# A change to a kernel

A Trainium2 kernel in Tile. Each change is traced through the code before it is run; then its result is given, and at the end why.

## The inputs

From the reference program:

~~~python
D_MODEL = 2048
BATCH = 1
SEQ = 256
DEPTH = 1
HEAD_DIM = 128
N_ATTN_HEADS = 8
ATTN_WIDTH = N_ATTN_HEADS * HEAD_DIM
CONV_CHANNELS = D_MODEL - ATTN_WIDTH
CONV_GROUPS = 8
MIX_WIDTH = ATTN_WIDTH + CONV_CHANNELS
IN_COLS = 3 * ATTN_WIDTH + 2 * CONV_CHANNELS
MOBA_BLOCK = 256
MOBA_TOPK = 3
Q_CHUNK = 64
CONV_WIDTH = 31
D_FF = 4 * D_MODEL
RMS_EPS = 1e-6
LN_EPS = 1e-5
kernel_name = 'hybrid_moba_conformer_layer'
_drawn_inputs = setup_inputs
def setup_inputs(seed: int = 0) -> dict:
    key = jax.random.key(seed)
    ks = jax.random.split(key, 14)
    f32 = jnp.float32
    def nrm(k, shape, scale):
        return jax.random.normal(k, shape, f32) * scale
    def gain(k, shape):
        return 1.0 + 0.02 * jax.random.normal(k, shape, f32)
    return {
        'x': nrm(ks[0], (BATCH, SEQ, D_MODEL), 1.0),
        'g_mix_pre': gain(ks[1], (DEPTH, D_MODEL)),
        'w_in': nrm(ks[2], (DEPTH, D_MODEL, IN_COLS), D_MODEL ** -0.5),
        'b_glu': nrm(ks[3], (DEPTH, 2 * CONV_CHANNELS), 0.02),
        'w_dw': nrm(ks[4], (DEPTH, CONV_WIDTH, CONV_CHANNELS), CONV_WIDTH ** -0.5),
        'b_dw': nrm(ks[5], (DEPTH, CONV_CHANNELS), 0.02),
        'ln_conv_g': gain(ks[6], (DEPTH, CONV_CHANNELS)),
        'ln_conv_b': nrm(ks[7], (DEPTH, CONV_CHANNELS), 0.02),
        'w_out': nrm(ks[8], (DEPTH, MIX_WIDTH, D_MODEL), MIX_WIDTH ** -0.5),
        'g_mix_post': gain(ks[9], (DEPTH, D_MODEL)),
        'g_ffn_pre': gain(ks[10], (DEPTH, D_MODEL)),
        'w_ff1': nrm(ks[11], (DEPTH, D_MODEL, D_FF), D_MODEL ** -0.5),
        'w_ff2': nrm(ks[12], (DEPTH, D_FF, D_MODEL), D_FF ** -0.5),
        'g_ffn_post': gain(ks[13], (DEPTH, D_MODEL)),
    }
def setup_inputs(seed=0):
    import zlib
    import numpy as np
    out = dict(_drawn_inputs(seed))
    spreads = {}
    factors = {'g_mix_pre': 3.007,
     'b_glu': 3.7,
     'ln_conv_g': 12.554,
     'ln_conv_b': 13.633,
     'g_mix_post': 3.733,
     'g_ffn_pre': 13.565,
     'g_ffn_post': 17.232,
     'b_dw': 5.899}
    for name, (base, spread) in spreads.items():
        noise = np.random.default_rng([zlib.crc32(name.encode()), seed]).standard_normal(out[name].shape)
        drawn = base * np.exp(spread * noise) if base else spread * noise
        out[name] = __import__('jax').numpy.asarray(drawn.astype(out[name].dtype))
    for name, factor in factors.items():
        out[name] = (out[name] * factor).astype(out[name].dtype)
    return out
~~~

## The kernel

This version passes the check below.

~~~python
from collections import deque
from contextlib import ExitStack
from functools import partial
import concourse.bass as bass
import concourse.tile as tile
from concourse import mybir
from concourse.masks import make_identity
from concourse._compat import with_exitstack
F32 = mybir.dt.float32
F32R = mybir.dt.float32r
BF16 = mybir.dt.bfloat16
AF = mybir.ActivationFunctionType
ALU = mybir.AluOpType
AX = mybir.AxisListType
P = 128
S = 256
NT = S // P
D = 2048
KD = D // P
AW = 1024
NH = 8
HD = 128
CC = 1024
GC = CC // P
CW = 31
PAD = CW - 1
FF = 8192
G = 512
CH = 1024
RMS_EPS = 1e-6
LN_EPS = 1e-5
MASKED = -1e36
@with_exitstack
def tile_hybrid_layer(
    ctx: ExitStack,
    tc: tile.TileContext,
    x: bass.AP,
    xt: bass.AP,
    vecs: bass.AP,
    weights: bass.AP,
    g_mix_post: bass.AP,
    g_ffn_post: bass.AP,
    out: bass.AP,
):
    nc = tc.nc
    x2, out2 = x[0], out[0]
    const = ctx.enter_context(tc.tile_pool(name="const", bufs=1))
    wpool = ctx.enter_context(tc.tile_pool(name="wpool", bufs=1))
    apool = ctx.enter_context(tc.tile_pool(name="apool", bufs=1))
    stat = ctx.enter_context(tc.tile_pool(name="stat", bufs=2))
    pmain = ctx.enter_context(tc.tile_pool(name="pmain", bufs=2, space=bass.MemoryType.PSUM))
    paux = ctx.enter_context(tc.tile_pool(name="paux", bufs=4, space=bass.MemoryType.PSUM))
    ones = const.tile([P, P], F32, name="ones")
    nc.vector.memset(ones, 1.0)
    eps4 = const.tile([P, 1], F32, name="eps4")
    nc.vector.memset(eps4, 4.0 * RMS_EPS)
    warm = const.tile([P, 1], F32, name="warm")
    nc.scalar.activation(warm, eps4, AF.Sigmoid)
    ph2 = None
    def aux(name):
        return paux.tile([P, G], F32, tag="aux", name=name)
    for _ in range(WARM):
        nc.tensor.matmul(aux("warm")[:, :P], ones, ones, start=True, stop=True)
    def acc():
        return pmain.tile([P, 2, G], F32, tag="mm", name="mm")
    due = {}
    fillers = deque()
    rate, credit = [RATE[0]], [0]
    clock = [0]
    def later(n, fn, *args):
        due.setdefault(clock[0] + n, deque()).append((fn, args))
    def tick():
        clock[0] += 1
        for fn, args in due.pop(clock[0], ()):
            fn(*args)
        credit[0] = min(credit[0] + rate[0], len(fillers))
        while credit[0] >= 1:
            credit[0] -= 1
            fillers.popleft()()
    low_engines = [(nc.vector,)]
    chunks = [0]
    words = [0]
    def load_raw(nk, width):
        n = nk * width
        chunk, at = divmod(words[0], CH)
        words[0] += n
        raw = wpool.tile([P, CH], F32, tag="raw", name="raw", bufs=RAW_BUFS)
        tc.keep_in_program_order(nc.sync.dma_start(raw[:, :n], weights[chunk, :, at:at + n]))
        return raw[:, :n]
    def load_w(nk, width):
        n = nk * width
        def view(t):
            return t[:, :n].rearrange("p (k c) -> p k c", k=nk)
        raw = load_raw(nk, width)
        hi = wpool.tile([P, CH], F32R, tag="whi", name="whi", bufs=SPLIT_BUFS)
        lo = wpool.tile([P, CH], F32R, tag="wlo", name="wlo", bufs=SPLIT_BUFS)
        nc.scalar.activation(hi[:, :n], raw, AF.Copy)
        chunks[0] += 1
        low_engines[0][chunks[0] % len(low_engines[0])].tensor_sub(lo[:, :n], raw, hi[:, :n].bitcast(F32))
        return view(hi), view(lo)
    def mm_rows(ps, a, ak, t, wh, wl, nk, first, last, pin=False):
        tok = slice(t * P, (t + 1) * P)
        for j in range(nk):
            h, l = a[:, ak + j, 0, tok], a[:, ak + j, 1, tok]
            m = nc.tensor.matmul(ps, h, wh[:, j, :], start=first and j == 0, stop=False)
            if pin and j == 0:
                tc.keep_in_program_order(m)
            nc.tensor.matmul(ps, h, wl[:, j, :], start=False, stop=False)
            nc.tensor.matmul(ps, l, wh[:, j, :], start=False, stop=last and j == nk - 1)
    def group_rows(a, ak0, nk, stagger=0, on_first=None, during=(), on_half=None):
        ps = acc()
        pt = [ps[:, t, :] for t in range(NT)]
        if on_half:
            pt[1] = [aux("half")[:, :S] for _ in range(2)]
        elif stagger:
            pt[1] = acc()[:, 1, :]
        def second(half, ak, wh, wl, first, last):
            cs = slice(half * S, (half + 1) * S)
            mm_rows(pt[1][half], a, ak, 1, wh[:, :, cs], wl[:, :, cs], 2, first, last)
        held = []
        for k in range(0, nk, 2):
            wh, wl = load_w(2, G)
            first, last = k == 0, k == nk - 2
            mm_rows(pt[0], a, ak0 + k, 0, wh, wl, 2, first, last)
            if k >= nk - 2 * stagger:
                held.append((ak0 + k, wh, wl, first, last))
            elif on_half:
                for half in range(2):
                    second(half, ak0 + k, wh, wl, first, last)
            else:
                mm_rows(pt[1], a, ak0 + k, 1, wh, wl, 2, first, last)
            if not (last and held):
                tick()
        if held:
            on_first(pt[0])
        if on_half:
            for half in range(2):
                for args in held:
                    second(half, *args)
                on_half(half, pt[1][half])
        elif held:
            for n, (ak, wh, wl, first, last) in enumerate(held):
                mm_rows(pt[1], a, ak, 1, wh, wl, 2, first, last, pin=True)
                if n < len(during):
                    during[n]()
                tick()
        return pt[1] if stagger else ps
    def mm_cols(ps, a, ak, wh, wl, nk, first, last, tok=slice(0, S), low=True, pin=False):
        for j in range(nk):
            for b in range(2):
                o = ps[:, b, :].rearrange("p (h s) -> p h s", h=2)
                cs = slice(b * P, (b + 1) * P)
                st, en = first and j == 0, last and j == nk - 1
                def with_low():
                    if low:
                        nc.tensor.matmul(o[:, 0, :], wl[:, j, cs], a[:, ak + j, 0, :],
                                         start=False, stop=False)
                if en:
                    with_low()
                m = nc.tensor.matmul(o[:, :, tok], wh[:, j, cs], a[:, ak + j, :, tok], start=st, stop=en)
                if pin and j == 0 and b == 0:
                    tc.keep_in_program_order(m)
                if not en:
                    with_low()
    def group_cols(a):
        ps = acc()
        for c in range(KD // 4):
            mm_cols(ps, a, 4 * c, *load_w(4, 2 * P), 4, c == 0, c == KD // 4 - 1)
            tick()
        return ps
    def mm_words(ps, a, ak, nk, first, last):
        w = load_raw(nk, 2 * P).rearrange("p (k c) -> p k c", k=nk)
        for j in range(nk):
            for b in range(2):
                nc.tensor.matmul(ps[:, b, :S], w[:, j, b * P:(b + 1) * P], a[:, ak + j, :],
                                 start=first and j == 0, stop=last and j == nk - 1)
    def group_words(a):
        ps = acc()
        for c in range(KD // 4):
            mm_words(ps, a, 4 * c, 4, c == 0, c == KD // 4 - 1)
            tick()
        return ps[:, :, :S]
    def first_cols(a, during, done):
        ps, held = (acc(), acc()), []
        per = KD // 4
        for n in range(2 * per):
            g, c = divmod(n, per)
            args = (ps[g], a, 4 * c, *load_w(4, 2 * P), 4, c == 0, c == per - 1)
            if n < len(during):
                mm_cols(*args[:-1], False, tok=slice(0, P), low=False)
                during[n]()
                held.append(args)
            if n < len(during) - 1:
                continue
            for args in (held if n < len(during) else (args,)):
                if n < len(during):
                    mm_cols(*args[:-2], False, args[-1], tok=slice(P, S), pin=True)
                else:
                    mm_cols(*args)
                if args[0] is ps[0] and args[-1]:
                    done(ps[0])
                tick()
        return ps[1]
    def merged(pool, ps, z=None, scale=1.0):
        tb = pool.tile([P, 2, S], F32, tag="tb", name="tb", bufs=2)
        nc.scalar.activation(tb, ps[:, :, S:], AF.Copy, scale=scale)
        if z is None:
            z = pool.tile([P, 2, S], F32, tag="z", name="z", bufs=4 if pool is ph2 else 2)
        nc.vector.scalar_tensor_tensor(z, ps[:, :, :S], scale, tb, op0=ALU.mult, op1=ALU.add)
        return z
    def over(a, n):
        return a[:, None, :].to_broadcast([P, n, S])
    def rsqrt_row(ss, prev4, name):
        v4 = stat.tile([P, 1], F32, name=f"v4_{name}")
        nc.vector.tensor_scalar(v4, ss, -4.0 / D, prev4, op0=ALU.mult, op1=ALU.subtract)
        y = stat.tile([P, 1], F32, name=f"y_{name}")
        nc.scalar.activation(y, ss, AF.Sqrt, scale=4.0 / D, bias=prev4)
        nc.vector.reciprocal(y, y)
        t = stat.tile([P, 1], F32, name=f"t_{name}")
        nc.vector.tensor_scalar(t, v4, y, y, op0=ALU.mult, op1=ALU.mult)
        r = stat.tile([P, 1], F32, name=f"r_{name}")
        nc.vector.tensor_scalar(r, t, 3.0, y, op0=ALU.add, op1=ALU.mult)
        return r
    def sums_before(cols, n, name):
        s = stat.tile([P, 1], F32, name=f"sb_{name}")
        nc.vector.reduce_sum(s, cols[:, :n], axis=AX.X)
        p4 = stat.tile([P, 1], F32, name=f"p4_{name}")
        nc.vector.tensor_scalar(p4, s, 4.0 / D, 4.0 * RMS_EPS, op0=ALU.mult, op1=ALU.add)
        return p4
    def square_sum(dst, src):
        junk = stat.tile([P, G], BF16, name="junk", bufs=1)
        nc.scalar.activation(junk[:, :src.shape[-1]], src, AF.Square, accum_out=dst)
    def token_rows(rs, dst):
        p = aux("prow")
        for t in range(NT):
            nc.tensor.transpose(p[:, t * P:(t + 1) * P], rs[t].to_broadcast([P, P]), ident)
        nc.vector.tensor_copy(dst, p[:, :S])
    cols = const.tile([P, NVEC], F32, name="cols")
    ident = const.tile([P, P], F32, name="ident")
    make_identity(nc, ident)
    def col(name, j):
        return cols[:, VEC_AT[name] + j:VEC_AT[name] + j + 1]
    def tap_col(g, k):
        return col("taps", g * CW + k)
    last_hi = [None]
    def high(dst, kb, src, gain, tok):
        last_hi[0] = nc.scalar.activation(dst[:, kb, 0, tok], src, AF.Copy, scale=gain)
    def low(dst, kb, src, gain, tok):
        nc.vector.scalar_tensor_tensor(dst[:, kb, 1, tok], src, gain,
                                       dst[:, kb, 0, tok].bitcast(F32),
                                       op0=ALU.mult, op1=ALU.subtract)
    xa = apool.tile([P, KD, 2, S], F32R, tag="a", name="xa")
    p1 = ExitStack()
    ph1 = p1.enter_context(tc.tile_pool(name="ph1", bufs=1))
    xg = ph1.tile([P, KD, S], F32, tag="ma", name="xg")
    def x_piece(k0, nk):
        at, to = KD + k0 * S if k0 else 0, KD + (k0 + nk) * S
        tc.keep_in_program_order(nc.sync.dma_start(xraw[:, at:to], xt[:, at:to]))
        v = xraw[:, to - nk * S:to].rearrange("p (k s) -> p k s", k=nk)
        for j in range(nk):
            nc.vector.tensor_scalar_mul(xg[:, k0 + j, :], v[:, j, :], xraw[:, k0 + j:k0 + j + 1])
        sq = ph1.tile([P, 4, S], F32, tag=("v", "pT")[k0 // 4 % 2], name="xsq", bufs=2)
        nc.gpsimd.tensor_mul(sq[:, :nk, :], v, v)
        n = nk
        while n > 1:
            n //= 2
            nc.gpsimd.tensor_add(sq[:, :n, :], sq[:, :n, :], sq[:, n:2 * n, :])
        if k0:
            nc.gpsimd.tensor_add(totx, totx, sq[:, 0, :])
        else:
            nc.gpsimd.tensor_copy(totx, sq[:, 0, :])
    Rx = const.tile([P, S], F32, name="Rx")
    r_x = []
    def lnt(name):
        return ph1.tile([P, S], F32, tag="lnt", name=name, bufs=4)
    totx = lnt("totx")
    def x_columns():
        p = aux("pss")
        for t in range(NT):
            nc.tensor.matmul(p[:, t:t + 1], totx[:, t * P:(t + 1) * P], ones[:, :1], start=True, stop=True)
        for t in range(NT):
            ss = stat.tile([P, 1], F32, name="ssx")
            nc.vector.tensor_copy(ss, p[:, t:t + 1])
            r_x.append(rsqrt_row(ss, eps4, f"x{t}"))
    dist = const.tile([P, 3 * P], F32, name="dist")
    def distances():
        for n, at in ((1, 0), (2, P)):
            tc.keep_in_program_order(
                nc.gpsimd.iota(dist[:, at:at + n * P], pattern=[[1, n * P]], base=-at,
                               channel_multiplier=-1, allow_small_or_imprecise_dtypes=True))
        dmask = ph1.tile([P, 3 * P], F32, tag="sc", name="dmask", bufs=2)
        nc.gpsimd.tensor_scalar(dmask, dist, 0.0, MASKED, op0=ALU.is_gt, op1=ALU.mult)
        nc.gpsimd.tensor_add(dist, dist, dmask)
    def first_groups():
        ps = (acc(), acc())
        z = [ph1.tile([P, 2, S], F32, tag="z", name="z", bufs=2) for _ in range(2)]
        k = 0
        for nk in FIRST:
            x_piece(k, nk)
            for g in range(2):
                mm_words(ps[g], xg, k, nk, k == 0, k + nk == KD)
                tick()
                if k + nk == KD:
                    nc.scalar.activation(z[g], ps[g][:, :, :S], AF.Copy)
            k += nk
        return z
    def split(dst, kb, n, src):
        hi = dst[:, kb:kb + n, 0, :]
        nc.scalar.activation(hi, src, AF.Copy)
        nc.vector.tensor_sub(dst[:, kb:kb + n, 1, :], src, hi.bitcast(F32))
    def split_x():
        token_rows(r_x, Rx)
        for k in range(0, KD, 4):
            xn = ph1.tile([P, 4, S], F32, tag="v", name="xn", bufs=2)
            nc.vector.tensor_mul(xn, xg[:, k:k + 4, :], over(Rx, 4))
            split(xa, k, 4, xn)
    def tap_work(g):
        yp = []
        def first():
            yp.append(aux("yp").rearrange("p (b s) -> p b s", b=2))
            for b in range(2):
                nc.scalar.activation(yp[0][:, b, :], hpad[:, g + b, :S], AF.Identity,
                                     scale=tap_col(g + b, 0), bias=col("bdw", g + b))
        def tap(b, k):
            nc.vector.scalar_tensor_tensor(yp[0][:, b, :], hpad[:, g + b, k:k + S], tap_col(g + b, k),
                                           yp[0][:, b, :], op0=ALU.mult, op1=ALU.add)
        def done():
            nc.scalar.activation(y[:, g:g + 2, :], yp[0], AF.Copy)
        fillers.insert(max(0, len(fillers) - AHEAD), first)
        fillers.extend(partial(tap, b, k) for b in range(2) for k in range(1, CW))
        fillers.append(done)
    def gate_out(z, g):
        sig = ph1.tile([P, 2, S], F32, tag="sig", name="sig")
        for b in range(2):
            nc.scalar.activation(sig[:, b, :], z[:, b, :], AF.Sigmoid, bias=col("bglu", GC + g + b))
        return sig
    def value_out(z, g, sig):
        for b in range(2):
            nc.vector.scalar_tensor_tensor(hpad[:, g + b, PAD:], z[:, b, :], col("bglu", g + b),
                                           sig[:, b, :], op0=ALU.add, op1=ALU.mult)
        tap_work(g)
    def glu(zg, zv, g):
        for z in (zg, zv):
            nc.gpsimd.tensor_mul(z, z, over(Rx, 2))
        value_out(zv, g, gate_out(zg, g))
    xraw = apool.tile([P, GC * (2 * S + PAD)], F32, tag="yx", name="xraw")
    zg, zv = first_groups()
    tc.keep_in_program_order(nc.sync.dma_start(cols, vecs))
    x_columns()
    later(1, split_x)
    distances()
    yx = apool.tile([P, GC * (2 * S + PAD)], F32, tag="yx", name="yx")
    hpad = yx[:, :GC * (S + PAD)].rearrange("p (g s) -> p g s", g=GC)
    y = yx[:, GC * (S + PAD):].rearrange("p (g s) -> p g s", g=GC)
    nc.gpsimd.memset(hpad[:, :, :PAD], 0.0)
    later(2, glu, zg, zv, 0)
    ps = group_words(xg)
    z = ph1.tile([P, 2, S], F32, tag="z", name="z", bufs=2)
    nc.vector.tensor_mul(z, ps, over(Rx, 2))
    low_engines[0], rate[0] = (nc.gpsimd,), RATE[1]
    for i in range(1, 4):
        sig = gate_out(z if i == 1 else merged(ph1, group_cols(xa)), 2 * i)
        value_out(merged(ph1, group_cols(xa)), 2 * i, sig)
    low_engines[0], rate[0] = (nc.vector, nc.gpsimd), RATE[2]
    def head_cols(ps, scale, tag):
        return merged(ph1, ps, ph1.tile([P, 2, S], F32, tag=tag, name=tag), scale)
    def scores(pair, qT, kT, pT):
        sc = ph1.tile([P, 2, 3 * P], F32, tag="sc", name="sc", bufs=2)
        mx = stat.tile([P, 2, 2], F32, name="mx")
        sm = stat.tile([P, 2, 2], F32, name="sm")
        for h in range(2):
            p = aux("psc")
            nc.tensor.matmul(p[:, :P], qT[:, h, :P], kT[:, h, :P], start=True, stop=True)
            nc.tensor.matmul(p[:, P:3 * P], qT[:, h, P:], kT[:, h, :], start=True, stop=True)
            slope = 2.0 ** (-8.0 * (2 * pair + h + 1) / NH)
            nc.vector.scalar_tensor_tensor(sc[:, h, :], dist, slope, p[:, :3 * P],
                                           op0=ALU.mult, op1=ALU.add)
        nc.vector.reduce_max(mx[:, :, 0], sc[:, :, :P], axis=AX.X)
        nc.vector.reduce_max(mx[:, :, 1], sc[:, :, P:], axis=AX.X)
        nc.vector.tensor_scalar_mul(mx, mx, -1.0)
        parts = [(h, t, sc[:, h, :P] if t == 0 else sc[:, h, P:]) for h in range(2) for t in range(NT)]
        for h, t, s in parts:
            nc.scalar.activation(s, s, AF.Exp, bias=mx[:, h, t:t + 1], accum_out=sm[:, h, t:t + 1])
        nc.vector.reciprocal(sm, sm)
        for h, t, s in parts:
            nc.vector.tensor_scalar_mul(s, s, sm[:, h, t:t + 1])
        later(3, weights_t, sc, pT)
    def weights_t(sc, pT):
        for h in range(2):
            p = aux("ppt")
            for j in range(3):
                nc.tensor.transpose(p[:, j * P:(j + 1) * P], sc[:, h, j * P:(j + 1) * P], ident)
            nc.scalar.activation(pT[:, h, :], p[:, :3 * P], AF.Copy)
    def values(half, pTs, v):
        for b in range(2):
            p = aux("pav").rearrange("p (j s) -> p j s", j=2)
            for j in range(2):
                h = 2 * b + j
                hs = slice(h * HD, (h + 1) * HD)
                nc.tensor.matmul(p[:, j, :], v[:, 0, hs], pTs[b][:, j, :2 * P], start=True, stop=False)
                nc.tensor.matmul(p[:, j, P:], v[:, 1, hs], pTs[b][:, j, 2 * P:], start=False, stop=True)
            split(ma, 4 * half + 2 * b, 2, p)
    def channel_mean(src, name):
        tot = lnt(f"tot_{name}")
        nc.vector.reduce_sum(tot, src.rearrange("p g s -> p s g"), axis=AX.X)
        p = aux(f"pm_{name}")
        nc.tensor.matmul(p[:, :S], ones, tot, start=True, stop=True)
        return p[:, :S]
    ysq = hpad[:, :, :S]
    def ln_1():
        mu = lnt("mu")
        nc.vector.tensor_scalar_mul(mu, channel_mean(y, "mu"), 1.0 / CC)
        nc.vector.tensor_sub(y, y, over(mu, GC))
        nc.scalar.activation(ysq, y, AF.Square)
    def ln_2():
        var = channel_mean(ysq, "var")
        v1 = lnt("v1")
        nc.vector.tensor_scalar(v1, var, 1.0 / CC, LN_EPS, op0=ALU.mult, op1=ALU.add)
        rs = lnt("rs")
        nc.scalar.activation(rs, v1, AF.Sqrt)
        nc.vector.reciprocal(rs, rs)
        tn = lnt("tn")
        nc.vector.tensor_mul(tn, rs, rs)
        nc.vector.tensor_mul(tn, tn, v1)
        nc.vector.tensor_scalar(tn, tn, -0.5, 1.5, op0=ALU.mult, op1=ALU.add)
        nc.vector.tensor_mul(rs, rs, tn)
        nc.vector.tensor_mul(y, y, over(rs, GC))
        for g in range(GC):
            last = nc.scalar.activation(ysq[:, g, :], y[:, g, :], AF.Silu,
                                        bias=col("lnb", g), scale=col("lng", g))
        with tc.issue_after(last.ins):
            nc.scalar.activation(warm, eps4, AF.Sqrt)
        for b in range(4):
            split(ma, GC + 2 * b, 2, ysq[:, 2 * b:2 * b + 2, :])
    def ln_when_ready():
        if fillers:
            later(1, ln_when_ready)
        else:
            low_engines[0] = (nc.vector,)
            ln_1()
            later(4, ln_2)
    ma = ph1.tile([P, KD, 2, S], F32R, tag="ma", name="ma")
    for half in range(2):
        pTs = []
        for b in range(2):
            qT = head_cols(group_cols(xa), HD ** -0.5, "qT")
            kT = head_cols(group_cols(xa), 1.0, "kT")
            pT = ph1.tile([P, 2, 3 * P], F32, tag="pT", name="pT", bufs=2)
            pTs.append(pT)
            later(3, scores, 2 * half + b, qT, kT, pT)
        if half:
            later(1, ln_when_ready)
        ps = group_rows(xa, 0, KD)
        v = ph1.tile([P, NT, G], F32, tag="v", name="v", bufs=2)
        nc.scalar.activation(v, ps, AF.Copy)
        later(1, values, half, pTs, v)
    gains = [ph1.tile([P, G], F32, tag=tag, name="gains") for tag in ("qT", "kT", "sig")]
    gains.append(ph1.tile([P, G], F32, tag="z", name="gains", bufs=2))
    for n in range(4):
        nc.gpsimd.dma_start(gains[n], g_mix_post[:, n * G:(n + 1) * G].to_broadcast([P, G]))
    part = []
    for c in range(3):
        ps = group_rows(ma, 0, NH)
        pc = ph1.tile([P, NT, G], F32, tag="v" if c < 2 else "pT", name="part", bufs=2)
        nc.scalar.activation(pc, ps, AF.Copy)
        part.append(pc)
    mg = ph1.tile([P, NT, G], F32, tag="pT", name="mg", bufs=2)
    xs = apool.tile([P, NT, D], F32, tag="yx", name="xs")
    nc.gpsimd.dma_start(xs, x2.rearrange("(t p) d -> p t d", p=P))
    ssq = [stat.tile([P, 4], F32, name=f"ssq{t}") for t in range(NT)]
    for c in range(3):
        ps = group_rows(ma, NH, GC)
        pc = part[c]
        nc.vector.tensor_add(pc, ps, pc)
        for t in range(NT):
            square_sum(ssq[t][:, c:c + 1], pc[:, t, :])
            nc.gpsimd.tensor_mul(pc[:, t, :], pc[:, t, :], gains[c])
    part.append(mg)
    p4m = [None] * NT
    ha = apool.tile([P, KD, 2, S], F32R, tag="a", name="ha")
    r_f = [None] * NT
    def mix_scale(t, ps):
        square_sum(ssq[t][:, 3:4], ps)
        r = rsqrt_row(ssq[t][:, 3:4], p4m[t], f"m{t}")
        for c in range(3):
            hidden(t, r, c)
        tc.keep_in_program_order(nc.vector.tensor_mul(mg[:, t, :], ps, gains[3]))
        hidden(t, r, 3)
    def hidden(t, r, c):
        hs = xs[:, t, c * G:(c + 1) * G]
        nc.vector.scalar_tensor_tensor(hs, part[c][:, t, :], r, hs, op0=ALU.mult, op1=ALU.add)
    def hidden_t(t, c):
        tok = slice(t * P, (t + 1) * P)
        pt = aux("pt")
        blocks = [(kb, pt[:, j * P:(j + 1) * P], col("gffn", kb))
                  for j, kb in enumerate(range(4 * c, 4 * c + 4))]
        for kb, src, gain in blocks:
            nc.tensor.transpose(src, xs[:, t, kb * P:(kb + 1) * P], ident)
        for kb, src, gain in blocks:
            high(ha, kb, src, gain, tok)
        for kb, src, gain in blocks:
            low(ha, kb, src, gain, tok)
    def hidden_scale(t):
        ss = stat.tile([P, 4], F32, name="ssh")
        with tc.issue_after(last_hi[0].ins):
            for c in range(4):
                square_sum(ss[:, c:c + 1], xs[:, t, c * G:(c + 1) * G])
        tot = stat.tile([P, 1], F32, name="toth")
        nc.vector.reduce_sum(tot, ss, axis=AX.X)
        r_f[t] = rsqrt_row(tot, eps4, f"h{t}")
    def before_last():
        for t in range(NT):
            p4m[t] = sums_before(ssq[t], 3, f"m{t}")
    later(2, before_last)
    def turned(t, *cs):
        return lambda: [hidden_t(t, c) for c in cs]
    ps1 = group_rows(ma, 0, KD, stagger=HOLD, on_first=lambda ps: mix_scale(0, ps),
                     during=[turned(0, *cs) for cs in TURN_FIRST])
    with tc.high_priority():
        mix_scale(1, ps1)
    Rf = const.tile([P, S], F32, name="Rf")
    NQ = 4
    QF = FF // NQ
    KQ = QF // P
    ssf = [stat.tile([P, 5], F32, name=f"ssf{t}") for t in range(NT)]
    p4f = [None] * NT
    def relu_squared(z, ua, kb):
        t = ph2.tile([P, 2, S], F32, name="rl", bufs=2)
        nc.vector.scalar_tensor_tensor(t, z, 0.0, over(Rf, 2), op0=ALU.max, op1=ALU.mult)
        nc.scalar.activation(ua[:, kb:kb + 2, 0, :], t, AF.Square)
        nc.gpsimd.tensor_mul(t, t, t)
        nc.vector.tensor_sub(ua[:, kb:kb + 2, 1, :], t, ua[:, kb:kb + 2, 0, :].bitcast(F32))
    low_engines[0] = (nc.gpsimd,)
    clock_1 = clock[0]
    later(5, hidden_scale, 0)
    later(6, hidden_scale, 1)
    later(8, token_rows, r_f, Rf)
    ps_first = []
    def first_done(ps):
        nonlocal ph2, gbc_ffn, fp
        p1.close()
        ph2 = ctx.enter_context(tc.tile_pool(name="ph2", bufs=1))
        gbc_ffn = ph2.tile([P, D], F32, name="gbc_ffn")
        nc.gpsimd.dma_start(gbc_ffn, g_ffn_post.to_broadcast([P, D]))
        fp = ph2.tile([P, NT, D], F32, name="fp")
        ps_first.append(merged(ph2, ps))
    gbc_ffn = fp = None
    ps_b = first_cols(ha, [turned(1, *cs) for cs in TURN_SECOND], first_done)
    ps_first.append(merged(ph2, ps_b))
    low_engines[0] = (nc.vector,)
    def out_part(t, ps, at, n, i):
        fc = fp[:, t, at:at + n]
        nc.vector.tensor_add(fc, ps, fc)
        square_sum(ssf[t][:, i:i + 1], fc)
        nc.gpsimd.tensor_mul(fc, fc, gbc_ffn[:, at:at + n])
    def out_scale(t, i):
        r = rsqrt_row(ssf[t][:, i:i + 1], p4f[t], f"f{t}")
        for a, b in OUT:
            cs = slice(a, b)
            nc.vector.scalar_tensor_tensor(fp[:, t, cs], fp[:, t, cs], r, xs[:, t, cs],
                                           op0=ALU.mult, op1=ALU.add)
            nc.sync.dma_start(out2[t * P:(t + 1) * P, cs], fp[:, t, cs])
    def before_out(t, n):
        p4f[t] = sums_before(ssf[t], n, f"f{t}")
    def out_first(ps):
        out_part(0, ps, 3 * G, G, 3)
        out_scale(0, 3)
    def out_half(half, ps):
        out_part(1, ps, 3 * G + half * S, S, 3 + half)
        if half:
            out_scale(1, 4)
        else:
            before_out(1, 4)
    for q in range(NQ):
        ua = ph2.tile([P, KQ, 2, S], F32R, tag="ua", name="ua")
        for c in range(QF // (2 * P)):
            if q or c > 2:
                relu_squared(merged(ph2, group_cols(ha)), ua, 2 * c)
                continue
            z = ps_first[c] if c < 2 else merged(ph2, group_cols(ha))
            later(max(1, clock_1 + AFTER_SCALE[c] - clock[0]), relu_squared, z, ua, 2 * c)
        for c in range(4):
            end = q == NQ - 1
            fc = fp[:, :, c * G:(c + 1) * G]
            if end and c == 3:
                later(1, before_out, 0, 3)
                group_rows(ua, 0, KQ, stagger=HOLD, on_first=out_first, on_half=out_half)
                continue
            ps = group_rows(ua, 0, KQ)
            if q == 0:
                nc.scalar.activation(fc, ps, AF.Copy)
                continue
            nc.vector.tensor_add(fc, ps, fc)
            if end:
                for t in range(NT):
                    square_sum(ssf[t][:, c:c + 1], fc[:, t, :])
                    nc.gpsimd.tensor_mul(fc[:, t, :], fc[:, t, :], gbc_ffn[:, c * G:(c + 1) * G])
WARM = 6
RAW_BUFS = 4
SPLIT_BUFS = 7
FIRST = (1, 1, 2, 2, 2, 2, 2, 2, 2)
RATE = (2, 5.5, 3)
AHEAD = 8
HOLD = 6
TURN_FIRST = ((), (0,), (1,), (2,), (3,))
TURN_SECOND = ((), (), (), (0,), (1,), (2, 3))
AFTER_SCALE = (9, 10, 13)
OUT = ((0, 256), (256, 512), (512, 1024), (1024, 1536), (1536, 1792), (1792, 2048))
_VECS = (("gffn", KD), ("bglu", 2 * GC), ("bdw", GC), ("lng", GC), ("lnb", GC),
         ("taps", GC * CW))
VEC_AT = {n: sum(c for _, c in _VECS[:i]) for i, (n, _) in enumerate(_VECS)}
NVEC = sum(c for _, c in _VECS)
def _layout(i):
    import numpy as np
    def block(w, k0, nk, c0, width):
        n = CH // width
        b = w[k0 * P:(k0 + nk) * P, c0:c0 + width].reshape(nk // n, n, P, width)
        return b.transpose(0, 2, 1, 3).reshape(nk // n, P, CH)
    w_in, w_out, w_ff1, w_ff2 = (np.asarray(i[n])[0] for n in ("w_in", "w_out", "w_ff1", "w_ff2"))
    W = 2 * P
    b = []
    cs = [slice(3 * AW + s * CC, 3 * AW + s * CC + W) for s in (1, 0)]
    at, first = 0, []
    for nk in FIRST:
        for c in cs:
            rows = w_in[at * P:(at + nk) * P, c].reshape(nk, P, W)
            first.append(rows.transpose(1, 0, 2).reshape(P, nk * W))
        at += nk
    b.append(np.concatenate(first, axis=1).reshape(P, -1, CH).transpose(1, 0, 2))
    for g in range(1, 4):
        b += [block(w_in, 0, KD, 3 * AW + CC + g * W, W), block(w_in, 0, KD, 3 * AW + g * W, W)]
    for h in range(2):
        for p in range(2):
            b += [block(w_in, 0, KD, s * AW + h * G + p * W, W) for s in range(2)]
        b.append(block(w_in, 0, KD, 2 * AW + h * G, G))
    b += [block(w_out, k0, NH, c * G, G) for k0 in (0, NH) for c in range(3)]
    b.append(block(w_out, 0, KD, 3 * G, G))
    for q in range(4):
        b += [block(w_ff1, 0, KD, q * D + c * W, W) for c in range(D // W)]
        b += [block(w_ff2, q * KD, KD, c * G, G) for c in range(4)]
    def columns(v):
        return np.asarray(v).reshape(-1, P).T
    taps = np.asarray(i["w_dw"])[0].reshape(CW, GC, P).transpose(2, 1, 0).reshape(P, GC * CW)
    vecs = [columns(i[n]) for n in ("g_ffn_pre", "b_glu", "b_dw", "ln_conv_g", "ln_conv_b")]
    x = np.asarray(i["x"])
    return {
        "x": x,
        "xt": np.concatenate([columns(i["g_mix_pre"]),
                              x[0].T.reshape(KD, P, S).transpose(1, 0, 2).reshape(P, KD * S)], axis=1),
        "vecs": np.concatenate(vecs + [taps], axis=1),
        "weights": np.concatenate(b),
        "g_mix_post": np.asarray(i["g_mix_post"]),
        "g_ffn_post": np.asarray(i["g_ffn_post"]),
    }
def kernel(**inputs):
    import numpy as _np
    import concourse.bacc as _bacc
    import concourse.tile as _tile
    from concourse import mybir as _mybir
    from concourse.bass_utils import run_bass_kernel_spmd as _run
    nc = _bacc.Bacc("TRN2", target_bir_lowering=False, num_devices=1)
    arrays, args = {}, []
    for name, a in _layout(inputs).items():
        a = _np.ascontiguousarray(a)
        arrays[f"in_{name}_dram"] = a
        args.append(nc.dram_tensor(f"in_{name}_dram", a.shape, _mybir.dt.from_np(a.dtype),
                                   kind="ExternalInput").ap())
    args.append(nc.dram_tensor("out_0_dram", (1, S, D), F32, kind="ExternalOutput").ap())
    with _tile.TileContext(nc, schedule_with_timeline_sim=True) as tc:
        tile_hybrid_layer(tc, *args)
    r = _run(nc, [arrays], core_ids=[0])
    return r.results[0]["out_0_dram"]
~~~

## The check

Each version is built for the chip and then run in the instruction-level simulator with its race detector on. The run must end, and the outputs must be finite and agree with the reference within bounds. A version can fail by a data race, a semaphore race, a deadlock, NaN or inf, wrong values, a read of memory that it has not written, or a refusal by the build. The simulator fills memory that was never written with NaN and refuses most reads of bytes that still belong to an earlier tile. Tile gives a tile its slot at its first write; tiles of one tag take their slots in the order in which the code first writes them, while other ready work may be reordered; a deadlock over slots is found when the kernel is built.

## Change 1, to the kernel above

~~~diff
--- before.py
+++ after.py
@@ -147,21 +147,20 @@
         return pt[1] if stagger else ps
     def mm_cols(ps, a, ak, wh, wl, nk, first, last, tok=slice(0, S), low=True, pin=False):
         for j in range(nk):
-            for b in range(2):
+            st, en = first and j == 0, last and j == nk - 1
+            def with_high(b):
                 o = ps[:, b, :].rearrange("p (h s) -> p h s", h=2)
-                cs = slice(b * P, (b + 1) * P)
-                st, en = first and j == 0, last and j == nk - 1
-                def with_low():
-                    if low:
-                        nc.tensor.matmul(o[:, 0, :], wl[:, j, cs], a[:, ak + j, 0, :],
-                                         start=False, stop=False)
-                if en:
-                    with_low()
-                m = nc.tensor.matmul(o[:, :, tok], wh[:, j, cs], a[:, ak + j, :, tok], start=st, stop=en)
+                m = nc.tensor.matmul(o[:, :, tok], wh[:, j, b * P:(b + 1) * P], a[:, ak + j, :, tok],
+                                     start=st, stop=en)
                 if pin and j == 0 and b == 0:
                     tc.keep_in_program_order(m)
-                if not en:
-                    with_low()
+            def with_low(b):
+                if low:
+                    nc.tensor.matmul(ps[:, b, :S], wl[:, j, b * P:(b + 1) * P], a[:, ak + j, 0, :],
+                                     start=False, stop=False)
+            for fn in ((with_low, with_high) if en else (with_high, with_low)):
+                fn(0)
+                fn(1)
     def group_cols(a):
         ps = acc()
         for c in range(KD // 4):
@@ -353,7 +352,7 @@
     hpad = yx[:, :GC * (S + PAD)].rearrange("p (g s) -> p g s", g=GC)
     y = yx[:, GC * (S + PAD):].rearrange("p (g s) -> p g s", g=GC)
     nc.gpsimd.memset(hpad[:, :, :PAD], 0.0)
-    later(2, glu, zg, zv, 0)
+    later(5, glu, zg, zv, 0)
     ps = group_words(xg)
     z = ph1.tile([P, 2, S], F32, tag="z", name="z", bufs=2)
     nc.vector.tensor_mul(z, ps, over(Rx, 2))
@@ -361,7 +360,7 @@
     for i in range(1, 4):
         sig = gate_out(z if i == 1 else merged(ph1, group_cols(xa)), 2 * i)
         value_out(merged(ph1, group_cols(xa)), 2 * i, sig)
-    low_engines[0], rate[0] = (nc.vector, nc.gpsimd), RATE[2]
+    low_engines[0], rate[0] = (nc.vector, nc.gpsimd, nc.gpsimd), RATE[2]
     def head_cols(ps, scale, tag):
         return merged(ph1, ps, ph1.tile([P, 2, S], F32, tag=tag, name=tag), scale)
     def scores(pair, qT, kT, pT):
@@ -383,7 +382,7 @@
             nc.scalar.activation(s, s, AF.Exp, bias=mx[:, h, t:t + 1], accum_out=sm[:, h, t:t + 1])
         nc.vector.reciprocal(sm, sm)
         for h, t, s in parts:
-            nc.vector.tensor_scalar_mul(s, s, sm[:, h, t:t + 1])
+            nc.scalar.activation(s, s, AF.Copy, scale=sm[:, h, t:t + 1])
         later(3, weights_t, sc, pT)
     def weights_t(sc, pT):
         for h in range(2):
@@ -599,7 +598,7 @@
 RAW_BUFS = 4
 SPLIT_BUFS = 7
 FIRST = (1, 1, 2, 2, 2, 2, 2, 2, 2)
-RATE = (2, 5.5, 3)
+RATE = (2, 5, 3)
 AHEAD = 8
 HOLD = 6
 TURN_FIRST = ((), (0,), (1,), (2,), (3,))
~~~

### Trace

1. Hunks in order.
 - `mm_cols`: per `j`, both high products are now grouped and both low products grouped. It touches the two banks of an accumulator (tag "mm") and `wh`, `wl`, `a`.
 - `later(5, glu, zg, zv, 0)` replaces `later(2, ...)`: tags "z" (bufs=2) and "sig" (default bufs=1 of `ph1`), `Rx`, `hpad`, and the tap fillers.
 - `low_engines` gets three entries: which engine writes `lo`.
 - `scores`: the final scaling of `s` moves from VectorE to ScalarE: `sc`, `sm`.
 - `RATE[1]` goes from 5.5 to 5: pace of the fillers.

2. `mm_cols`, plain call. `ps` is [P, 2, 512] fp32, so `b` selects one 2 KiB bank. For c=0, j=0: `st` is true and `with_high(0)`, `with_high(1)` each start a group over all 512 columns of their own bank. Then `with_low(0)`, `with_low(1)` add into `ps[:, b, :S]`, which is the same 256 columns as the old `o[:, 0, :]`. Middle trip j=1: no flags, high then low. Last trip c=3, j=3: `en` is true, so low 0, low 1, high 0, high 1 with `stop=True`. With nk=4, `st` and `en` never meet in one `j`. The Trainium skill's PSUM page says `first_mm` clears the bits of the bank that holds the output, so the start of bank 1 leaves bank 0 alone. The closures read `st`, `en`, `j` in the iteration that defines them.

3. `mm_cols` from `first_cols`. The early pass has `tok=slice(0, P)`, `low=False`, `last` False: the start at c=0 clears the whole bank's bits and writes columns 0..127 and 256..383. The held pass has `first` False and `tok=slice(P, S)`; its j=0 high product overwrites columns 128..255 and 384..511, since their bits are clear, and the low product follows within the same `j`. Does a low product reach columns 128..255 before a high one has set them? At j=0 of c=0 `en` is false, so high comes first for each bank. The pinned instruction is still the first matmul of the call. Closed.

4. `later(5, glu, ...)`: when does it run? `later` files the call under `clock[0] + 5`. `first_groups` has ended with 9 x 2 = 18 ticks, so clock is 18 and the call is due at 23. `x_columns` and `distances` do not tick. `group_words(xg)` runs `KD // 4` = 4 trips, ticks 19, 20, 21, 22. `split_x` runs at 19, so `Rx` is written there. Under the old code `glu` ran at 20, inside `group_words`. Now it is due one tick beyond the end of `group_words`.

5. The lines written between tick 22 and tick 23, in program order:
 - `z = ph1.tile([P, 2, S], F32, tag="z", name="z", bufs=2)` and `nc.vector.tensor_mul(z, ps, over(Rx, 2))`;
 - i=1: `sig = gate_out(z if i == 1 else ...)`, which makes a "sig" tile and writes it by `nc.scalar.activation(sig[:, b, :], z[:, b, :], AF.Sigmoid, ...)`;
 - `group_cols(xa)` starts, c=0 issues its matmuls, then `tick()` reaches 23 and calls `glu`.

6. Slots of "z". `first_groups` creates two tiles, `zg` and `zv`, both written by `AF.Copy` at the end of the first groups: both slots are taken. The new `z` is the third tile of the tag. Its first write is the `tensor_mul`, which needs either `zg` or `zv` released. A release depends on all accessors of the tile. `zg` is accessed by the gpsimd multiply in `glu` and by `gate_out(zg, g)`; `zv` by the gpsimd multiply and by `value_out(zv, g, ...)`. All of these now stand after `tensor_mul(z, ...)` in the program.

7. Could the scheduler let `glu` run ahead while the `tensor_mul` waits for a slot? Other ready work may be reordered, and the two gpsimd multiplies depend only on `Rx`, `zg`, `zv`. So the test is whether the rest of `glu` is ready. `gate_out(zg, 0)` makes its own "sig" tile: `ph1.tile([P, 2, S], F32, tag="sig", name="sig")`, one slot. Tiles of one tag are first written in the order of the code, and the first writes now stand as sig of i=1 (from `z`), then sig of `glu` (from `zg`).

8. Follow the chain.
 - sig of `glu` comes after sig of i=1, and needs its slot back after `value_out` of i=1 has read it.
 - sig of i=1 reads `z`, so it comes after the `tensor_mul`.
 - the `tensor_mul` needs the slot of `zg` or `zv`.
 - `zg` is free only after `gate_out(zg)` has written the sig of `glu`; `zv` only after `value_out(zv, 0, sig)` has read that same sig.
 Both candidate slots lead back to the sig of `glu`, so the cycle is closed, with no alternative slot. In the old order, `glu` at tick 20 put sig of `glu` first, and both slots came free before `z` was written. The cycle does not depend on timing or on engine speed.

9. Remaining places. Three `low_engines` entries: `chunks[0] % 3` picks VectorE once and GpSimd twice; raw, hi and lo lie in SBUF, legal for GpSimd. In `scores`, `nc.scalar.activation(s, s, AF.Copy, scale=sm[...])` takes a [P, 1] SBUF pointer as scale, the form `high` uses with `gain`; the Trainium skill's ScalarE page allows per-partition scale operands. `sm` comes from VectorE's `reciprocal`, a dependency Tile tracks. `RATE[1]` of 5 delays taps only, and `ln_when_ready` waits for an empty `fillers`.

10. Weighing: the matmul regrouping, the engine choices and the rate hold. The slot cycle of steps 6 to 8 between tags "z" and "sig" is certain on every schedule, and is met while slots are being allotted, before any value is computed. The forecast is a deadlock, found when the kernel is built.

Verdict before the run: it deadlocks (chance of passing: 3 in 100).

### Result

The version deadlocked.

~~~text
DeadlockException: Deadlock detected!
Tile xs_2587 (needed by I-2588, InstDMACopy from kernel.py::468) is waiting for a slot of tag 'yx' of pool 'apool' (bufs=1); all of that tag's slots are held by yx_302.
Tile z_365 (needed by I-366, InstTensorTensor from kernel.py::358) is waiting for a slot of tag 'z' (without tag= or offset=, a tile's tag is its name) of pool 'ph1' (bufs=2); all of that tag's slots are held by z_108, z_109.
Tile mm_494 (needed by I-501, InstMatmult from kernel.py::153) is waiting for a slot of tag 'mm' (without tag= or offset=, a tile's tag is its name) of pool 'pmain' (bufs=2); all of that tag's slots are held by mm_304, mm_370.
Tile whi_696 (needed by I-698, InstActivation from kernel.py::97) is waiting for a slot of tag 'whi' (without tag= or offset=, a tile's tag is its name) of pool 'wpool' (bufs=7); all of that tag's slots are held by whi_497, whi_524, whi_551, whi_578, whi_613, whi_640, whi_667.
Tile raw_809 (needed by I-810, InstDMACopy from kernel.py::88) is waiting for a slot of tag 'raw' (without tag= or offset=, a tile's tag is its name) of pool 'wpool' (bufs=4); all of that tag's slots are held by raw_694, raw_728, raw_755, raw_782.
If the tiles on a line above must be live at the same time, raise bufs= for their tag or give some of them another tag.
  line 668, in kernel: with _tile.TileContext(nc, schedule_with_timeline_sim=True) as tc:
~~~

## Trying a fix

Steps 6 to 8 found it: z_365 at line 358 waits for z_108 and z_109, which `glu`, due at tick 23, frees only later. A repair must call `glu` before that write. Tick 22, the last in `group_words`, keeps most of the delay and needs no space.

~~~diff
--- before.py
+++ after.py
@@ -353,5 +353,5 @@
     y = yx[:, GC * (S + PAD):].rearrange("p (g s) -> p g s", g=GC)
     nc.gpsimd.memset(hpad[:, :, :PAD], 0.0)
-    later(5, glu, zg, zv, 0)
+    later(4, glu, zg, zv, 0)
     ps = group_words(xg)
     z = ph1.tile([P, 2, S], F32, tag="z", name="z", bufs=2)
~~~

At tick 22 `glu` writes its sig first and reads `zg` and `zv` before the new `z` is written, so the cycle opens. The risk is late taps: 146 fillers remain at tick 42, 2 at tick 90, none after 91. `ln_1` then runs at 92 and `ln_2` at 96, before `ma` is read from `NH` and `xs` takes "yx" after tick 102. A pass is likely. Chance of passing: 90 in 100.

The patched version passed the check.

The run confirms the cure in the simulator only, as the patched version was not run on a chip. The patch opens the cycle with no added order and gives up one tick of the delay. "A repair must call `glu` before that write" is too strong: by the code four "z" slots would also open the cycle, if space allows; no run tried it. The forecast's filler counts fit the code, but the run prints none.

## Why change 1 failed

The stated rule that tiles of one tag are first written in code order decides the case: both gates write a "sig" tile, so the gate of `glu` cannot overtake the gate of i=1. Before the change, `later(2, glu, zg, zv, 0)` ran at tick 20, inside `group_words`, so its gate came first in "sig" and both "z" slots could free.

On a chip. The build stops while the instructions are being ordered, so no program exists and nothing reaches a chip.

The trace in hindsight. The forecast was right. Steps 4 to 8 decided it and hold. The message confirms the wait for a "z" slot; it does not print the "sig" link, which step 8 derived from code order. The patched version keeps the regrouped `mm_cols`, the three `low_engines` entries, the ScalarE scaling and the 5 in `RATE`, so the result settles that these pass the check together; no run tested one of them alone.

To carry over. When a deferred call moves to a later tick, count the ticks. If it now comes after the first write of a tile that waits for a slot which the call must free, check that no instruction which frees that slot must itself wait for that tile, be it directly or through a second tag that both share.
